# A change to a kernel

A Trainium2 kernel in raw Bass. Each change is traced through the code before it is run; then its result is given, and at the end why.

## The inputs

From the reference program:

~~~python
D_MODEL = 1024
BATCH = 1
SEQ = 1024
DEPTH = 1
CTX_LEN = 256
GRID_W = 64
D_MIX = D_MODEL
W_A = D_MIX // 4
W_B = D_MIX // 4
W_C = D_MIX // 4
W_D = D_MIX - W_A - W_B - W_C
MLSTM_HEADS = 4
MLSTM_HD = W_A // MLSTM_HEADS
MLSTM_CHUNK = 64
SGU_GROUPS = 4
SGU_GD = W_B // SGU_GROUPS
SGU_CHUNK = 128
CONV_WIDTH = 31
CONV_PAD = CONV_WIDTH // 2
S5_P = 16
S5_GROUPS = W_D // S5_P
S5_N = 64
D_FF = -(-8 * D_MODEL // (3 * 256)) * 256
ALPHA = (2 * DEPTH) ** 0.25
BETA = (8 * DEPTH) ** -0.25
LN_EPS = 1e-5
OFF_B = 4 * W_A + 4 * MLSTM_HEADS
OFF_C = OFF_B + 2 * W_B
OFF_D = OFF_C + 2 * W_C
P_IN = OFF_D + W_D
_first_inputs = first_inputs
_narrow_inputs = first_inputs
EPS = 1e-6
CONV_WIDTH_2 = 4
MIX_WIDTH = 2 * D_MODEL
ATT_HEAD_DIM = 64
ATT_WIDTH = MIX_WIDTH // 4
ATT_HEADS = ATT_WIDTH // ATT_HEAD_DIM
Q_BLOCK = 128
SSD_HEAD_DIM = 64
SSD_WIDTH = MIX_WIDTH // 2
SSD_HEADS = SSD_WIDTH // SSD_HEAD_DIM
SSD_GROUPS = 2
SSD_STATE = 128
SSD_CHUNK = 128
DT_MIN = 0.001
def setup_inputs(seed=0):
    out = dict(first_inputs(seed))
    for name, value in second_inputs(seed + 1).items():
        if name != "x":
            out[name + "_2"] = value
    return out
def setup_inputs(seed=0):
    import zlib
    import numpy as np
    out = dict(_drawn_inputs(seed))
    spreads = {}
    factors = {'s5_glu_b': 8.0,
     'norm_g_2': 6.458,
     'q_norm_g_2': 8.0,
     'k_norm_g_2': 8.0,
     'forget_b_2': 8.0,
     'ssd_conv_b_2': 64.0,
     'ssd_dt_bias_2': 2.919,
     'ssd_d_2': 200.0,
     'ssd_norm_g_2': 47.361,
     'lru_conv_b_2': 8.0,
     'lru_w_a_2': 6.585,
     'lru_b_a_2': 200.0,
     'lru_w_x_2': 3.319,
     'lru_b_x_2': 64.0}
    for name, (base, spread) in spreads.items():
        noise = np.random.default_rng([zlib.crc32(name.encode()), seed]).standard_normal(out[name].shape)
        drawn = base * np.exp(spread * noise) if base else spread * noise
        out[name] = jnp.asarray(drawn.astype(out[name].dtype))
    for name, factor in factors.items():
        out[name] = (out[name] * factor).astype(out[name].dtype)
    return out
~~~

## The kernel

This version passes the check below. Parts that the changes do not touch are left out, as marked.

~~~python
import math
from contextlib import ExitStack, contextmanager
import concourse.bass as bass
from concourse import mybir
P = 128
F32 = mybir.dt.float32
ALU = mybir.AluOpType
ACT = mybir.ActivationFunctionType
AX = mybir.AxisListType.X
PSB = 512
D = 1024
KT = D // P
T = 1024
NT = T // P
HALF = 512
TC = 256
NTC = TC // P
W_MIX = D // 4
HEADS, HD = 4, 64
O_Q, O_K, O_V, O_O, O_G = 0, W_MIX, 2 * W_MIX, 3 * W_MIX, 4 * W_MIX
O_B = O_G + 4 * HEADS
O_C = O_B + 2 * W_MIX
O_D = O_C + 2 * W_MIX
P_IN = O_D + W_MIX
CONV_W, CONV_PAD, GRID = 31, 15, 64
ROWS = T // GRID
S5G, S5P, S5N = 16, 16, 64
# ... lines 28 to 31 left out
FT = D_FF // P
ALPHA = 2.0 ** 0.25
# ... lines 34 to 52 left out
class Named:
    def __init__(self, by_name):
        self.by_name = by_name
    def __getattr__(self, name):
        return self.by_name[name]
class Arena:
    def __init__(self, tensor, size):
        self.t, self.size = tensor, size
# ... lines 61 to 76 left out
COL = {}
# ... lines 78 to 80 left out
        COL[_name] = (_at, _n)
# ... lines 82 to 92 left out
BASE = 2048
assert M_SMALL + 300 < BASE
TILE8 = KT * T
X0 = BASE
H0 = X0 + TILE8
C0 = H0 + TILE8
Z0 = C0 + KT * TC
Z_TILES = 12
KC0 = Z0 + Z_TILES * T
# ... lines 102 to 107 left out
WR0 = U5C0 + 2048
# ... lines 109 to 111 left out
def clear_if_used_up(nc, n):
    if used_semaphores[0] + n > N_SEMAPHORES:
        free = sorted(nc.released_uncleared_semaphores)
        with nc.Block() as block:
            @block.gpsimd
            def _(pool):
                first = free[0]
                for a, b in zip(free, free[1:] + [None]):
                    if b != a + 1:
                        pool.sem_clear(range(first, a + 1))
                        first = b
        used_semaphores[0] = 0
def semaphores(nc, S, ctx, prefix, names):
    n = len(names.split())
    if S.group is None:
        clear_if_used_up(nc, n)
    used_semaphores[0] += n
    return Named({n: ctx.enter_context(nc.semaphore(f"{prefix}_{n}")) for n in names.split()})
@contextmanager
def memory(S):
    if S.group is None:
        with ExitStack() as ctx:
            yield ctx
    else:
        yield S.group[0]
@contextmanager
def block_of(nc, S):
    if S.group is None:
        with nc.Block() as block:
            yield block
    else:
        yield S.group[1]
def beside(n_semaphores, *stages):
# ... lines 145 to 153 left out
                S.group = None
    return run
def psum(nc, ctx, name, *shape):
    return ctx.enter_context(nc.psum_tensor(name, [P, *shape], F32))
# ... lines 158 to 177 stand in the diff
                n = 0
                for p, pack in enumerate(PACKS):
                    at = 0
                    for name, k in pack:
# ... lines 182 to 186 left out
                        else:
                            flat = {1: "a -> a", 2: "a b -> (a b)", 3: "a b c -> (a b c)"}[len(a.shape)]
                            v = (a.rearrange(flat) if len(a.shape) > 1 else a).rearrange("(r q) -> r q", q=P)
                            sp.dma_start(rows[at:at + k, p, :], v).then_inc(s.rows, 16)
                            n += 1
                        at += k
                S.n_rows = n
                sp.dma_start(xtok, I["x"].rearrange("b (i p) d -> p (b i) d", p=P)).then_inc(s.xin, 16)
# ... lines 195 to 209 stand in the diff
                for m in (S.ones, S.t_le, S.t_ge, S.t_lt, S.t_gt):
                    pool.memset(m, 1.0).then_inc(s.memset, 1)
                pool.memset(S.mean, 1.0 / D).then_inc(s.memset, 1)
                pool.wait_ge(s.memset, 7)
                pool.affine_select(out=S.ident, in_=S.ident, compare_op=ALU.not_equal, fill=1.0, base=0,
                                   pattern=[[-1, P]], channel_multiplier=1).then_inc(s.masks, 1)
                for m, sign, op in ((S.t_le, 1, ALU.is_ge), (S.t_ge, -1, ALU.is_ge),
                                    (S.t_lt, 1, ALU.is_gt), (S.t_gt, -1, ALU.is_gt)):
                    pool.affine_select(out=m, in_=m, compare_op=op, fill=0.0, base=0, pattern=[[sign, P]],
                                       channel_multiplier=-sign).then_inc(s.masks, 1)
            @block.tensor
            def _(pe):
                pe.wait_ge(s.masks, 5)
                pe.wait_ge(s.rows, 16 * S.n_rows)
# ... lines 224 to 252 stand in the diff
                dve.wait_ge(s.dve, 1)
                for half in (slice(0, 64), slice(64, 128)):
                    nc.vector.memset(S.blk[half, half], 1.0 / 64)
                at = 0
                for p, pack in enumerate(PACKS):
                    k = sum(n for _, n in pack)
                    dve.wait_ge(s.turned, p + 1)
# ... lines 260 to 304 stand in the diff
    with memory(S) as ctx:
# ... lines 306 to 312 stand in the diff
                for j in range(4):
                    sp.dma_start(slots[j], weights(j)).then_inc(loaded[j], 16)
                if irregular:
                    for m in range(4, n_tiles):
                        sp.wait_ge(s.done, halves * (m - 3))
                        sp.dma_start(slots[m % 4], weights(m)).then_inc(loaded[m % 4], 16)
# ... lines 319 to 324 left out
            def _(pe):
                with pe.Fori(0, n_tiles // 4) as i:
                    for j in range(4):
                        pe.wait_ge(loaded[j], i * 16 + 16)
# ... lines 329 to 351 stand in the diff
                    copy_out(nc.scalar, act)
            else:
                @block.vector
                def _(dve):
                    copy_out(nc.vector, dve)
class Chain:
    def __init__(self, engine, sem):
        self.engine, self.sem, self.n = engine, sem, 0
    def __call__(self, ins):
        ins.then_inc(self.sem, 1)
        self.n += 1
        self.engine.wait_ge(self.sem, self.n)
def stage_project_1(nc, I, S):
    w = I["w_in"].rearrange("l (k p) n -> p (l k) n", p=P)
    first = [O_Q, O_Q + P, O_K, O_K + P, O_O, O_O + P, O_B, O_B + P] + [O_C + i * P for i in range(4)]
    funcs = [ACT.Copy] * 4 + [ACT.Sigmoid] * 2 + [ACT.Gelu_apprx_tanh] * 2 + [ACT.Copy] * 2 + [ACT.Sigmoid] * 2
# ... lines 368 to 374 stand in the diff
    wt = A.view(WR0, KT, n_tok)
    wd = A.view(WR0 + KT * n_tok, KT, W_MIX)
    wk = A.view(WR0 + KT * (n_tok + W_MIX), KT, W_MIX)
    w = I["w_in"].rearrange("l (k p) n -> p (l k) n", p=P)
    jobs = []
    for i in range(NT):
        tok = slice(i * P, (i + 1) * P)
        jobs.append((lambda k, tok=tok: S.hT[:, k, tok], lambda k: wt[:, k, 0:272], P, 272, "vg", i))
        jobs.append((lambda k, tok=tok: S.hT[:, k, tok], lambda k: wt[:, k, 272:528], P, 256, "sv", i))
    for i in range(NTC):
        tok = slice(i * P, (i + 1) * P)
        jobs.append((lambda k, tok=tok: S.ctxT[:, k, tok], lambda k: wt[:, k, 0:272], P, 272, "vg", NT + i))
    for j in range(S5L):
        jobs.append((lambda k, j=j: S.hT[:, k, j::S5L], lambda k: wd[:, k, :], P, 256, "s5", j))
    for j in range(S5L):
        jobs.append((lambda k, j=j: S.ctxT[:, k, j::S5L], lambda k: wd[:, k, :], S5CC, 256, "s5c", j))
# ... lines 391 to 407 stand in the diff
                for a, b, off, n in ((0, 256, O_V, 256), (256, 272, O_G, 16), (272, 528, O_B + W_MIX, 256)):
                    sp.dma_start(wt[:, :, a:b], w[:, :, off:off + n]).then_inc(s.wt, 16)
                sp.dma_start(wd, w[:, :, O_D:O_D + W_MIX]).then_inc(s.wd, 16)
                sp.dma_start(wk, w[:, :, O_K:O_K + W_MIX]).then_inc(s.wk, 16)
            @block.tensor
            def _(pe):
                pe.wait_ge(s.wt, 48)
                for n, (sta, mov, rows, cols, kind, _) in enumerate(jobs):
                    if n == 2 * NT + NTC:
# ... lines 417 to 454 stand in the diff
        cut = [slice(0, HALF), slice(HALF, T)]
# ... lines 456 to 461 stand in the diff
                            mm = pe.matmul(ps[:, h, :], S.ones, src(k)[:, cut[h]], start=(k == 0),
                                           stop=(k == n_tiles - 1))
                        mm.then_inc(s.sums, 1)
                for h in range(2):
                    pe.wait_ge(s.squared, n_tiles * (h + 1))
# ... lines 467 to 471 left out
            def _(dve):
# ... lines 473 to 479 left out
                for h in range(2):
                    dve.wait_ge(s.var, h + 1)
                    nc.vector.tensor_scalar(rs[:, cut[h]], ps[:, 2 + h, :], 1.0 / count, eps, ALU.mult, ALU.add)\
                        .then_inc(s.root, 1)
# ... lines 484 to 489 stand in the diff
            @block.scalar
            def _(act):
                for h in range(2):
                    for k in range(n_tiles):
                        if center:
# ... lines 495 to 497 left out
                for h in range(2):
                    act.wait_ge(s.root, h + 1)
                    nc.scalar.activation(rs[:, cut[h]], rs[:, cut[h]], ACT.Sqrt).then_inc(s.inverse, 1)
                for h in range(2):
                    for k in range(n_tiles):
# ... lines 503 to 513 stand in the diff
                nc.vector.memset(pad[:, :, 0:CONV_PAD], 0.0).then_inc(s.pads, 1)
                nc.vector.memset(pad[:, :, CONV_PAD + GRID:], 0.0).then_inc(s.pads, 1)
                for c in range(2):
                    nc.vector.tensor_tensor(pad[:, c * ROWS:(c + 1) * ROWS, CONV_PAD:CONV_PAD + GRID],
                                            S.z[:, 8 + c, :].rearrange("p (r t) -> p r t", r=ROWS),
# ... lines 519 to 521 left out
                for w in range(CONV_W):
                    for c in range(2):
                        src = pad[:, c * ROWS:(c + 1) * ROWS, w:w + GRID]
# ... lines 525 to 528 left out
                        else:
                            dve.wait_ge(s.taps, 2 * (w - 1) + c + 1)
                            nc.vector.scalar_tensor_tensor(out=a, in0=src, scalar=col(S, "conv_w", 2 * w + c),
                                                           in1=a, op0=ALU.mult, op1=ALU.add).then_inc(s.taps, 1)
    def final(act, k, h, cut):
# ... lines 534 to 540 stand in the diff
    ws = A.view(WR0, G, P)
    wsT = A.view(WR0 + 512, G, P)
    bs = A.view(WR0 + 1024, G, P)
    lnw = A.view(WR0 + 1536, W_MIX)
    lnb = A.view(WR0 + 1792, W_MIX)
    st = A.view(WR0 + 2048, NT, 6)
    mv = A.view(WR0 + 2100, NT, 2)
    rs = A.view(WR0 + 2120, NT)
# ... lines 549 to 554 left out
            def _(sp):
                sp.dma_start(ws, I["sgu_w"].rearrange("l g t s -> t (l g) s")).then_inc(s.ws, 16)
                sp.dma_start(bs[0:1, :, :], I["sgu_b"]).then_inc(s.rows, 16)
                sp.dma_start(lnw, I["sgu_ln_w"].broadcast_to([P, W_MIX])).then_inc(s.rows, 16)
                sp.dma_start(lnb, I["sgu_ln_b"].broadcast_to([P, W_MIX])).then_inc(s.rows, 16)
# ... lines 560 to 588 left out
            def _(act):
                act.wait_ge(s.root, 1)
                nc.scalar.activation(rs, rs, ACT.Sqrt).then_inc(s.root, 1)
# ... lines 592 to 620 left out
def stage_mlstm_gates(nc, I, S):
    A = S.arena
    N = NT + NTC
# ... lines 624 to 627 left out
    rows = A.view(C0, N * P)[0:8, :]
    first = A.view(WR0 + 500, 1)[0:8, :]
    with memory(S) as ctx:
# ... lines 631 to 633 left out
        pm = psum(nc, ctx, "mg_m", PSB)
# ... lines 635 to 637 left out
            def _(sp):
                sp.dma_start(bias, I["mlstm_gate_bias"].broadcast_to([P, 16])).then_inc(s.bias, 16)
# ... lines 640 to 679 left out
            def _(act):
                act.wait_ge(s.act, 1)
                nc.scalar.activation(e, e, ACT.Exp).then_inc(s.exped, 1)
                act.wait_ge(s.exped, 1)
                nc.scalar.activation(ln, e, ACT.Ln, bias=1.0).then_inc(s.exped, 1)
                act.wait_ge(s.act, 2)
                nc.scalar.activation(S.expn, S.expn, ACT.Exp, scale=-1.0)
# ... lines 687 to 710 left out
def stage_mlstm(nc, I, S):
    A = S.arena
    N = NT + NTC
# ... lines 714 to 724 left out
    with memory(S) as ctx:
# ... lines 726 to 729 left out
        with block_of(nc, S) as block:
            @block.tensor
            def _(pe):
# ... lines 733 to 755 left out
                for t, (h, o, i) in enumerate(tiles):
                    if t + 1 < len(tiles):
                        scores(t + 1)
                    for d in range(2):
# ... lines 760 to 763 left out
                        for j in range(a // P, b // P):
                            last = j if d == 0 else NT - 1
# ... lines 766 to 799 left out
            def _(dve):
# ... lines 801 to 805 left out
                def divide(h):
                    for d in range(2):
# ... lines 808 to 817 left out
                        else:
                            tmp = S.htmp.rearrange("p c j d -> p (c j) d")
# ... lines 820 to 841 left out
def stage_mlstm_out(nc, I, S):
    A = S.arena
    h = S.htok
    NH = NT * HEADS
# ... lines 846 to 848 left out
    rs = A.view(WR0 + 4200, NH)
    with memory(S) as ctx:
        s = semaphores(nc, S, ctx, "mo", "dve root turned out")
        ps = psum(nc, ctx, "mo_ps", 4, PSB)
# ... lines 853 to 873 left out
            def _(act):
                act.wait_ge(s.root, 1)
                nc.scalar.activation(rs, rs, ACT.Sqrt).then_inc(s.root, 1)
# ... lines 877 to 899 left out
def s5_views(S):
    A = S.arena
    V = Views()
    DT = 2 * KT
    z = Z0 + 6 * T
    V.ca = [A.view(z + i * DT * 9 * S5P, DT, 9 * S5P) for i in range(2)]
# ... lines 906 to 917 left out
    V.T = [A.view(H0, S5G, P), A.view(C0, S5G, P)]
# ... lines 919 to 924 left out
def stage_s5_params(nc, I, S):
    V = s5_views(S)
    A = S.arena
    DT = 2 * KT
    ld, dt, are, aim, x, y, k1, k2, mag, cs, sn, a1, n1, q_re, q_im, w1, w2, w3, u_re, u_im, v_re, v_im, r8, w4 = V.p
    S.s5_r8, S.s5_u = r8, (u_re, u_im)
# ... lines 931 to 1116 left out
def stage_s5(nc, I, S):
    V = s5_views(S)
    A = S.arena
    DT = 2 * KT
# ... lines 1121 to 1176 left out
            def _(act):
                for b in range(4):
                    act.wait_ge(s.out, b + 1)
                    g0 = 8 * (b // 2) + b % 2
                    nc.scalar.activation(
                        V.yc.rearrange("c j (g p) -> c g j p", g=S5G)[:, g0:g0 + 7:2, :, :],
                        po[:, b, :].rearrange("c (g j p) -> c g j p", g=4, j=S5L),
                        ACT.Gelu_apprx_tanh).then_inc(s.gelu, 1)
# ... lines 1185 to 1241 left out
    A = S.arena
# ... lines 1243 to 1246 left out
        ps = psum(nc, ctx, "s7_ps", 4, PSB)
        with block_of(nc, S) as block:
            @block.sync
            def _(sp):
                sp.dma_start(gw, I["s5_glu_w"].rearrange("l (k p) n -> p (l k) n", p=P)).then_inc(s.w, 16)
# ... lines 1252 to 1261 left out
            def _(act):
                for n in range(4):
                    m, h = n // 2, n % 2
                    act.wait_ge(s.done, n + 1)
                    nc.scalar.activation(sig[:, m, h * HALF:(h + 1) * HALF], ps[:, n, :], ACT.Sigmoid,
                                         bias=col(S, "s5_glu_b", m)).then_inc(s.sig, 1)
            @block.vector
            def _(dve):
                for m in range(2):
                    dve.wait_ge(s.sig, 2 * m + 2)
                    nc.vector.tensor_tensor(S.yT[:, 6 + m, :], V.ys[:, m, :], sig[:, m, :], ALU.mult)
# ... lines 1273 to 1277 left out
            def _(sp):
                sp.dma_start(dst, src).then_inc(s.copied, 16)
                sp.wait_ge(s.copied, 16)
# ... lines 1281 to 1287 left out
    def evac(dve, bank, m, h):
        cut = slice(h * HALF, (h + 1) * HALF)
        return dve.scalar_tensor_tensor(out=r[:, m, cut], in0=bank, scalar=S.mod[:, m + 16, 0:1],
                                        in1=S.xT[:, m, cut], op0=ALU.mult, op1=ALU.add)
# ... lines 1292 to 1298 left out
    tmp = S.arena.view(Z0 + TILE8, KT, T)
    rs = S.arena.view(Z0 + 2 * TILE8, T)
# ... lines 1301 to 1305 left out
        ring = Z0 + FT * T
        slots = [S.arena.view(ring + i * KT * P, KT, P) for i in range(4)]
        tmp = [S.arena.view(ring + 4 * KT * P + i * HALF, HALF) for i in range(4)]
        loaded = [s.w0, s.w1, s.w2, s.w3]
        ps = psum(nc, ctx, "f1_ps", 8, PSB)
# ... lines 1311 to 1338 left out
            def _(act):
                with act.Fori(0, FT // 2) as i:
                    for n in range(4):
                        act.wait_ge(s.done, i * 4 + (n + 1))
                        act.wait_ge(s.free, i * 4 + (n + 1))
                        nc.scalar.activation(tmp[n], ps[:, 2 * n, :], ACT.Silu).then_inc(s.silu, 1)
            @block.vector
            def _(dve):
                dve.sem_inc(s.free, 4)
                with dve.Fori(0, FT // 2) as i:
                    for n in range(4):
                        dve.wait_ge(s.silu, i * 4 + (n + 1))
                        nc.vector.tensor_tensor(S.hid[:, i * 2 + n // 2, (n % 2) * HALF:(n % 2 + 1) * HALF],
                                                tmp[n], ps[:, 2 * n + 1, :], ALU.mult).then_inc(s.free, 1)
# ... lines 1353 to 1357 left out
        slots = [S.arena.view(Z0 + FT * T + i * FT * P, FT, P) for i in range(2)]
        loaded = [s.w0, s.w1]
        ps = psum(nc, ctx, "f2_ps", 8, PSB)
        with block_of(nc, S) as block:
            @block.sync
            def _(sp):
                for j in range(2):
                    sp.dma_start(slots[j], w[:, :, bass.ts(j, P)]).then_inc(loaded[j], 16)
                with sp.Fori(1, KT // 2) as i:
                    for j in range(2):
                        sp.wait_ge(s.done, i * 4 + (2 * j - 2))
                        sp.dma_start(slots[j], w[:, :, bass.ts(i * 2 + j, P)]).then_inc(loaded[j], 16)
# ... lines 1370 to 1395 left out
    tmp = S.arena.view(Z0, KT, T)
    rs = S.arena.view(Z0 + TILE8, T)
# ... lines 1398 to 1409 left out
    tmp = S.arena.view(Z0, KT, T)
    rs = S.arena.view(Z0 + TILE8, T)
# ... lines 1412 to 1423 left out
        ps = psum(nc, ctx, f"{name}_ps", 8, PSB)
        views = []
        for _, n in parts:
            views.append(S.arena.view(at, KT, n))
            at += KT * n
        jobs = [(i, q) for i in range(NT) for q in range(len(parts))]
        with block_of(nc, S) as block:
            @block.sync
            def _(sp):
                for (off, n), v in zip(parts, views):
                    sp.dma_start(v, w[:, :, off:off + n]).then_inc(s.w, 16)
# ... lines 1435 to 1445 left out
            def _(act):
                for n, (i, q) in enumerate(jobs):
                    act.wait_ge(s.done, n + 1)
                    evac(nc.scalar, ps[:, n % 8, 0:parts[q][1]], i, q).then_inc(s.free, 1)
# ... lines 1450 to 1453 left out
    def evac(act, bank, i, q):
        out = (v[:, i, :], fd[:, i, 0:ATT_H], fd[:, i, ATT_H:])[q]
        return act.activation(out, bank, ACT.Copy)
    project_tokens(nc, S, "pv", w, [(V_OFF, ATT_W), (F_OFF, ATT_H), (DT_OFF, SSD_H)], FX0, evac)
def stage_att_norm(nc, I, S):
    A = S.arena
# ... lines 1460 to 1462 left out
    rs = A.view(FX0 + 2 * T, 2, T)
# ... lines 1464 to 1468 left out
        pm = psum(nc, ctx, "an_m", 4, PSB)
# ... lines 1470 to 1473 left out
            def _(sp):
                sp.dma_start(fb, I["forget_b_2"].broadcast_to([P, ATT_H])).then_inc(s.bias, 16)
# ... lines 1476 to 1536 left out
    A = S.arena
# ... lines 1538 to 1540 left out
    cb = A.view(FX0, 2, T)
# ... lines 1542 to 1551 left out
        s = semaphores(nc, S, ctx, "at", "rows rowsc masked scores logits m exped turned copied pv out inv")
# ... lines 1553 to 1680 left out
        ps = psum(nc, ctx, "ao_ps", 8, PSB)
        with block_of(nc, S) as block:
            @block.tensor
            def _(pe):
                for n in range(8):
                    m, half = n // 2, n % 2
                    for i in range(4):
                        t = pe.transpose(ps[:, n, i * P:(i + 1) * P], y[:, 4 * half + i, m * P:(m + 1) * P], S.ident)
                    t.then_inc(s.turned, 1)
            @block.vector
            def _(dve):
                for n in range(8):
                    m, cut = n // 2, slice((n % 2) * HALF, (n % 2 + 1) * HALF)
                    dve.wait_ge(s.turned, n + 1)
                    nc.vector.tensor_tensor(mix[:, m, cut], ps[:, n, :], za[:, m, cut], ALU.mult)
def dense_conv(nc, S, name, weights, n_tiles, taps, bias, out, ring_at, pad_at):
    pads = [S.arena.view(pad_at + j * (T + 4), T + 4) for j in range(4)]
    with memory(S) as ctx:
        s = semaphores(nc, S, ctx, name, "w0 w1 w2 w3 bank_free done copied conv taps zero")
        slots = [S.arena.view(ring_at + i * KT * P, KT, P) for i in range(4)]
        loaded = [s.w0, s.w1, s.w2, s.w3]
        ps = psum(nc, ctx, f"{name}_ps", 8, PSB)
# ... lines 1703 to 1753 left out
    at, _ = COL[name]
    return lambda m, w: S.cols[:, bass.ds(m + (at + w * n_tiles), 1)]
def stage_lru(nc, I, S):
    A = S.arena
    w = I["w_in_2"].rearrange("l (k p) n -> p (l k) n", p=P)
    at = QK0
# ... lines 1760 to 1762 left out
    ring = FX0 + 4 * T
    bd = A.view(FX0 + 4 * T, 8, P)
    bat, _ = COL["lru_conv_b_2"]
# ... lines 1766 to 1773 left out
        ps = psum(nc, ctx, "lr_ps", 8, PSB)
        with block_of(nc, S) as block:
            @block.sync
            def _(sp):
                sp.wait_ge(s.zero, 1)
                for n, name in enumerate(("lru_w_a_2", "lru_w_x_2")):
                    for e2 in range(2):
                        sp.dma_start(bd[64 * e2:64 * e2 + 64, 4 * n:4 * n + 4, 64 * e2:64 * e2 + 64],
                                     I[name].rearrange("l (t e) d o -> e d (l t) o", e=2)[e2]).then_inc(s.bd, 16)
# ... lines 1783 to 1849 left out
    A = S.arena
    src, dst = A.view(FD0, 192), A.view(FE0, 192)
# ... lines 1852 to 1856 left out
            def _(dve):
                nc.vector.tensor_copy(dst, src).then_inc(s.moved, 1)
def stage_project_ssd(nc, I, S):
    A = S.arena
    w = I["w_in_2"].rearrange("l (k p) n -> p (l k) n", p=P)
    xc = A.view(XC0, 12, T)
    bat, _ = COL["ssd_conv_b_2"]
# ... lines 1864 to 1871 left out
    with memory(S) as ctx:
        s = semaphores(nc, S, ctx, "st", "silu turned free")
        ps = psum(nc, ctx, "st_ps", 4, PSB)
        jobs = [(m, h) for m in range(10) for h in range(2)]
        with block_of(nc, S) as block:
            @block.scalar
            def _(act):
                for m in range(12):
                    nc.scalar.activation(xc[:, m, :], xc[:, m, :], ACT.Silu).then_inc(s.silu, 1)
# ... lines 1881 to 1891 left out
            def _(dve):
                for n, (m, h) in enumerate(jobs):
                    dve.wait_ge(s.turned, n + 1)
                    dst = xt[:, 4 * h:4 * h + 4, m * P:(m + 1) * P] if m < 8 else \
                        bt[:, 4 * h:4 * h + 4, (m - 8) * P:(m - 7) * P]
                    nc.vector.tensor_copy(dst, ps[:, n % 4, :].rearrange("p (i n) -> p i n", i=4)).then_inc(s.free, 1)
def stage_ssd(nc, I, S):
    A = S.arena
# ... lines 1900 to 1905 left out
    at = XC0
# ... lines 1907 to 1931 left out
            def _(sp):
                for dst, name in ((dtb, "ssd_dt_bias_2"), (alog, "ssd_a_log_2"), (dsk, "ssd_d_2")):
                    sp.dma_start(dst, I[name].broadcast_to([P, SSD_H])).then_inc(s.in_, 16)
# ... lines 1935 to 2088 left out
def stage_out(nc, I, S):
    A = S.arena
# ... lines 2091 to 2097 left out
    with memory(S) as ctx:
        s = semaphores(nc, S, ctx, "fo", "x w0 w1 done copied o0 o1 o2 o3")
        sent = [s.o0, s.o1, s.o2, s.o3]
        ps = psum(nc, ctx, "fo_ps", 8, PSB)
        jobs = [(q, i) for q in range(2) for i in range(NT)]
# ... lines 2103 to 2132 left out
            def _(act):
                for n, (q, i) in enumerate(jobs):
                    act.wait_ge(s.done, n + 1)
                    if n >= 4:
                        act.wait_ge(sent[n % 4], 16 * (n // 4))
                    nc.scalar.activation(ot[:, n % 4, :], ps[:, n % 8, :], ACT.Copy).then_inc(s.copied, 1)
def build(nc, I, out, upto=99, dumps=()):
    used_semaphores[0] = 0
    with ExitStack() as ctx:
        S = Views()
        S.group = None
        arena = ctx.enter_context(nc.sbuf_tensor("arena", [P, SIZE], F32))
        A = S.arena = Arena(arena, SIZE)
        S.ident, S.ones, S.mean, S.t_le, S.t_ge, S.t_lt, S.t_gt, S.blk = (
            A.view(m, P) for m in (M_IDENT, M_ONES, M_MEAN, M_TLE, M_TGE, M_TLT, M_TGT, M_BLK))
        S.cols = A.view(M_COLS, N_COLS)
        S.mod = A.view(M_MOD, 48, 2)
        S.cs = A.view(M_CS, KT, 2)
        S.sc1 = A.view(M_SC1, KT, 2)
        S.sc2 = A.view(M_SC2, KT)
        S.small = A.view(M_SMALL, 300)
        S.x_w, S.x_b, S.h_w, S.h_b = (A.view(M_WX + 8 * i, KT) for i in range(4))
        S.xT = A.view(X0, KT, T)
        S.hT = A.view(H0, KT, T)
        S.ctxT = A.view(C0, KT, TC)
        S.yT = S.hT
        S.z = A.view(Z0, Z_TILES, T)
        S.kc = A.view(KC0, 2, TC)
        S.vt = A.view(VT0, (NT + NTC) * HEADS, HD + 1)
        S.gates = A.view(GT0, NT + NTC, 16)
        S.sv = A.view(SV0, NT, W_MIX)
        S.u5 = A.view(U50, S5G, S5L, S5P)
        S.u5c = A.view(U5C0, S5G, S5L, S5P)
        S.a = A.view(M_SMALL, NT + NTC, 8)
        S.expn = A.view(M_SMALL + 80, NT, 8)
        S.M = [A.view(H0 + d * T, T)[0:8, :] for d in range(2)]
        S.htok = A.view(Z0 + 10 * T, NT * HEADS, HD).rearrange("p (i h) d -> p i h d", h=HEADS)
        S.htmp = A.view(C0, 8, HD).rearrange("p (c j) d -> p c j d", c=2)
        S.hid = A.view(Z0, FT, T)
        S.crow = A.view(C0, T)[0:ATT_H, :]
        S.out = out
        S.kept = [nc.dram_tensor(f"kept_{i}", (P, TILE8), F32, kind="Internal").ap() for i in range(2)]
        for n, stage in enumerate(STAGES):
            if n < upto:
                stage(nc, I, S)
        for i, (d, at, n) in enumerate(dumps):
            with nc.semaphore(f"dump{i}") as sd, nc.Block() as block:
                @block.sync
# ... lines 2181 to 2187 stand in the diff
          stage_lru, stage_keep_dt, stage_project_ssd, stage_ssd, stage_out]
_OUT = (1, T, D)
def kernel(**inputs):
    import numpy as _np
# ... lines 2192 to 2202 left out
~~~

## The check

Each version is built for the chip and then run in the instruction-level simulator with its race detector on. The run must end, and the outputs must be finite and agree with the reference within bounds. A version can fail by a data race, a semaphore race, a deadlock, NaN or inf, wrong values, a read of memory that it has not written, or a refusal by the build. The simulator fills memory that was never written with NaN and refuses most reads of bytes that still belong to an earlier tile. The race detector takes semaphore waits and drains, with what follows from them, as order. Queue order serves between TensorE's matmuls and transposes, except in the row-tile case below; on another engine it does not order a compute instruction's write after an earlier compute instruction's read, whatever the distance. It also counts as data races, when nothing orders them, two engines on one PSUM bank and 32-partition quadrant, reads included; two matmuls from different row tiles of one tiling mode into one bank and quadrant; and two Pool instructions in which different Q7 cores both read or both write the same 16 partitions, the cores being counted from each operand's start partition. A wait on an engine's compute instruction covers its earlier compute instructions. Most reads of SBUF or PSUM bytes last written under another tensor's name are refused, padding included.

## Change 1, to the kernel above

~~~diff
--- before.py
+++ after.py
@@ -158,20 +158,70 @@
 def col(S, name, i=0, n=1, parts=slice(0, P)):
     at, _ = COL[name]
     return S.cols[parts, at + i:at + i + n]
+MOD_N = 6 * D // HALF
+MOD_H = 2 * D // HALF
+class Modulation:
+    def __init__(self, nc, S, ctx, name, first, last, ring, rows):
+        self.nc, self.S, self.chunks, self.ring, self.rows = nc, S, list(range(first, last)), ring, rows
+        self.n = len(self.chunks)
+        slots = " ".join(f"w{i}" for i in range(len(ring)))
+        self.s = semaphores(nc, S, ctx, name, slots + " done rowc turned")
+        self.loaded = [self.s.by_name[f"w{i}"] for i in range(len(ring))]
+        self.ps = psum(nc, ctx, f"{name}_ps", 2, PSB)
+        self.turns = psum(nc, ctx, f"{name}_t", PSB)
+    def load(self, engine, w, n):
+        r = len(self.ring)
+        if n >= r:
+            engine.wait_ge(self.s.done, n - r + 1)
+        m = self.chunks[n]
+        engine.dma_start(self.ring[n % r], w[:, :, m * HALF:(m + 1) * HALF]).then_inc(self.loaded[n % r], 16)
+    def products(self, pe):
+        r, s = len(self.ring), self.s
+        def turn(n):
+            pe.wait_ge(s.rowc, n + 1)
+            for j in range(4):
+                at = 2 * (4 * n + j)
+                t = pe.transpose(self.turns[:, at:at + 2], self.rows[n % 2][:, j * P:(j + 1) * P],
+                                 self.S.ident[0:2, 0:2])
+            t.then_inc(s.turned, 1)
+        for n in range(self.n):
+            pe.wait_ge(self.loaded[n % r], 16 * (n // r + 1))
+            if n >= 2:
+                pe.wait_ge(s.rowc, n - 1)
+            for k in range(KT):
+                mm = pe.matmul(self.ps[0:2, n % 2, :], self.S.cs[:, k, :], self.ring[n % r][:, k, :],
+                               start=(k == 0), stop=(k == KT - 1))
+            mm.then_inc(s.done, 1)
+            if n:
+                turn(n - 1)
+        turn(self.n - 1)
+    def finish(self, dve):
+        s = self.s
+        for n in range(self.n):
+            dve.wait_ge(s.done, n + 1)
+            if n >= 2:
+                dve.wait_ge(s.turned, n - 1)
+            self.nc.vector.tensor_copy(self.rows[n % 2], self.ps[0:2, n % 2, :]).then_inc(s.rowc, 1)
+        dve.wait_ge(s.turned, self.n)
+        at, _ = COL["b_mod"]
+        a, m = 4 * self.chunks[0], 4 * self.n
+        return self.nc.vector.tensor_tensor(
+            self.S.mod[:, a:a + m, :], self.turns[:, 0:2 * m].rearrange("p (a b) -> p a b", b=2),
+            self.S.cols[:, at + a:at + a + m].unsqueeze(2).broadcast_to([P, m, 2]), ALU.add)
 def stage_constants(nc, I, S):
     with memory(S) as ctx:
-        s = semaphores(nc, S, ctx, "c", "memset masks rows xin cin turned bank_free cols act silu mod_w0 mod_w1 mod_w2 "
-                                     "slot_free mod_mm dve h")
+        s = semaphores(nc, S, ctx, "c", "memset masks rows xin cin turned h_out x_out cols silu dve")
         A = S.arena
         xtok = A.view(Z0, NT, D)
         ctok = A.view(Z0 + NT * D, NTC, D)
-        rows = A.view(H0, 3, P)
-        ring = [A.view(Z0 + (NT + NTC) * D + i * 4096, KT, 512) for i in range(3)]
-        mod_w = [s.mod_w0, s.mod_w1, s.mod_w2]
-        n_mod = 6 * D // 512
-        ps = psum(nc, ctx, "c_turn", 6, PSB)
-        pm = psum(nc, ctx, "c_mod", PSB)
-        n_rows_dma = 0
+        rows = A.view(Z0 + 10 * D, 3, P)
+        ring = [A.view(Z0 + 11 * D + i * KT * HALF, KT, HALF) for i in range(4)]
+        mod_rows = [A.view(Z0 + 28 * D + i * HALF, HALF)[0:2, :] for i in range(2)]
+        md = Modulation(nc, S, ctx, "ca", 0, MOD_H, ring, mod_rows)
+        B = 4
+        ps = psum(nc, ctx, "c_turn", B, PSB)
+        w_mod = I["w_mod"].rearrange("l (k p) n -> p (l k) n", p=P)
+        turns = [(k, src, n0, n) for k in range(KT) for src, n0, n in ((xtok, 0, 4), (xtok, 4, 4), (ctok, 0, 2))]
         with block_of(nc, S) as block:
             @block.sync
             def _(sp):
@@ -195,15 +245,16 @@
                 sp.dma_start(ctok, I["ctx"].rearrange("b (i p) d -> p (b i) d", p=P)).then_inc(s.cin, 16)
             @block.scalar
             def _(act):
-                for m in range(n_mod):
-                    if m >= 3:
-                        act.wait_ge(s.slot_free, m - 2)
-                    act.dma_start(ring[m % 3], I["w_mod"].rearrange("l (k p) n -> p (l k) n", p=P)[
-                        :, :, m * 512:m * 512 + 512]).then_inc(mod_w[m % 3], 16)
-                    if m == 2:
-                        act.wait_ge(s.cols, 3)
-                        nc.scalar.activation(S.cs[:, :, 0], col(S, "c", 0, 8), ACT.Silu).then_inc(s.silu, 1)
-                        nc.scalar.activation(S.cs[:, :, 1], col(S, "c_ctx", 0, 8), ACT.Silu).then_inc(s.silu, 1)
+                for n in range(md.n):
+                    md.load(act, w_mod, n)
+                act.wait_ge(s.cols, 3)
+                nc.scalar.activation(S.cs[:, :, 0], col(S, "c", 0, 8), ACT.Silu).then_inc(s.silu, 1)
+                nc.scalar.activation(S.cs[:, :, 1], col(S, "c_ctx", 0, 8), ACT.Silu).then_inc(s.silu, 1)
+                for b, (k, src, n0, n) in enumerate(turns):
+                    if src is xtok:
+                        act.wait_ge(s.turned, 3 + b + 1)
+                        nc.scalar.activation(S.xT[:, k, n0 * P:(n0 + n) * P], ps[:, (3 + b) % B, 0:n * P], ACT.Copy,
+                                             scale=ALPHA).then_inc(s.x_out, 1)
             @block.gpsimd
             def _(pool):
                 pool.memset(S.ident, 0.0).then_inc(s.memset, 1)
@@ -224,29 +275,19 @@
                 for p, pack in enumerate(PACKS):
                     k = sum(n for _, n in pack)
                     pe.transpose(ps[:, p, 0:k], rows[0:k, p, :], S.ident[0:k, 0:k]).then_inc(s.turned, 1)
+                pe.wait_ge(s.silu, 2)
+                md.products(pe)
                 pe.wait_ge(s.xin, 16)
                 pe.wait_ge(s.cin, 16)
-                b = 3
-                for k in range(KT):
-                    for src, dst_tiles in ((xtok, 4), (xtok, 8), (ctok, 2)):
-                        n0 = {4: 0, 8: 4, 2: 0}[dst_tiles]
-                        n1 = {4: 4, 8: 8, 2: 2}[dst_tiles]
-                        if b >= 6:
-                            pe.wait_ge(s.bank_free, b - 5)
-                        for i in range(n0, n1):
-                            t = pe.transpose(ps[:, b % 6, (i - n0) * P:(i - n0 + 1) * P],
-                                             src[:, i, k * P:(k + 1) * P], S.ident)
-                        t.then_inc(s.turned, 1)
-                        b += 1
-                pe.wait_ge(s.silu, 2)
-                for m in range(n_mod):
-                    pe.wait_ge(mod_w[m % 3], 16 * (m // 3 + 1))
-                    for j in range(4):
-                        for k in range(KT):
-                            mm = pe.matmul(pm[:, (4 * m + j) * 2:(4 * m + j) * 2 + 2],
-                                           ring[m % 3][:, k, j * P:(j + 1) * P], S.cs[:, k, :],
-                                           start=(k == 0), stop=(k == KT - 1))
-                    mm.then_inc(s.slot_free, 1)
+                for b, (k, src, n0, n) in enumerate(turns):
+                    old = b - B
+                    if old >= 0:
+                        pe.wait_ge(s.h_out, old + 1)
+                        pe.wait_ge(s.x_out, sum(1 for t in turns[:old + 1] if t[1] is xtok))
+                    for i in range(n):
+                        t = pe.transpose(ps[:, (3 + b) % B, i * P:(i + 1) * P],
+                                         src[:, n0 + i, k * P:(k + 1) * P], S.ident)
+                    t.then_inc(s.turned, 1)
             @block.vector
             def _(dve):
                 nc.vector.memset(S.blk, 0.0).then_inc(s.dve, 1)
@@ -260,45 +301,49 @@
                     nc.vector.tensor_copy(S.cols[:, at:at + k], ps[:, p, 0:k]).then_inc(s.cols, 1)
                     at += k
                 dve.wait_ge(s.cols, 3)
-                nc.vector.memset(S.small[:, 0:1], 0.0).then_inc(s.bank_free, 3)
-                b = 3
-                for k in range(KT):
-                    for n in (4, 8, 2):
-                        dve.wait_ge(s.turned, b + 1)
-                        if n == 2:
-                            dst, w = S.ctxT[:, k, :], TC
-                        else:
-                            dst, w = S.xT[:, k, (n - 4) * P:n * P], HALF
-                        nc.vector.tensor_copy(dst, ps[:, b % 6, 0:w]).then_inc(s.bank_free, 1)
-                        b += 1
-                dve.wait_ge(s.slot_free, n_mod)
-                at, _ = COL["b_mod"]
-                nc.vector.tensor_tensor(S.mod, pm[:, 0:96].rearrange("p (a b) -> p a b", b=2),
-                                        S.cols[:, at:at + 48].unsqueeze(2).broadcast_to([P, 48, 2]),
-                                        ALU.add).then_inc(s.dve, 1)
+                md.finish(dve).then_inc(s.dve, 1)
                 dve.wait_ge(s.dve, 2)
                 nc.vector.tensor_scalar(S.sc1, S.mod[:, 8:16, :], 1.0, None, ALU.add).then_inc(s.dve, 1)
+                dve.wait_ge(s.dve, 3)
+                for b, (k, src, n0, n) in enumerate(turns):
+                    dve.wait_ge(s.turned, 3 + b + 1)
+                    if src is ctok:
+                        dst, q = S.ctxT[:, k, :], 1
+                    else:
+                        dst, q = S.hT[:, k, n0 * P:(n0 + n) * P], 0
+                    nc.vector.tensor_scalar(dst, ps[:, (3 + b) % B, 0:n * P], S.sc1[:, k, q:q + 1],
+                                            S.mod[:, k, q:q + 1], ALU.mult, ALU.add).then_inc(s.h_out, 1)
+def stage_mod_rest(nc, I, S):
+    A = S.arena
+    with memory(S) as ctx:
+        s = semaphores(nc, S, ctx, "cc", "dve")
+        ring = [A.view(KC0 + i * KT * HALF, KT, HALF) for i in range(2)] + [A.view(WR0 + 4 * KT * P, KT, HALF)]
+        md = Modulation(nc, S, ctx, "cb", MOD_H, MOD_N, ring,
+                        [A.view(WR0 + 8 * KT * P + i * HALF, HALF)[0:2, :] for i in range(2)])
+        w_mod = I["w_mod"].rearrange("l (k p) n -> p (l k) n", p=P)
+        with block_of(nc, S) as block:
+            @block.gpsimd
+            def _(pool):
+                for n in range(md.n):
+                    md.load(pool, w_mod, n)
+            @block.tensor
+            def _(pe):
+                md.products(pe)
+            @block.vector
+            def _(dve):
+                md.finish(dve).then_inc(s.dve, 1)
+                dve.wait_ge(s.dve, 1)
                 nc.vector.tensor_scalar(S.sc2, S.mod[:, 32:40, 0], 1.0, None, ALU.add).then_inc(s.dve, 1)
                 w, b = col(S, "ln1_w", 0, KT), col(S, "ln1_b", 0, KT)
                 nc.vector.tensor_scalar(S.x_w, w, ALPHA, None, ALU.mult)
                 nc.vector.tensor_scalar(S.x_b, b, ALPHA, None, ALU.mult)
-                dve.wait_ge(s.dve, 4)
+                dve.wait_ge(s.dve, 2)
                 nc.vector.tensor_tensor(S.h_w, w, S.sc2, ALU.mult)
                 nc.vector.tensor_tensor(S.h_b, b, S.sc2, ALU.mult).then_inc(s.dve, 1)
-                dve.wait_ge(s.dve, 5)
+                dve.wait_ge(s.dve, 3)
                 nc.vector.tensor_tensor(S.h_b, S.h_b, S.mod[:, 24:32, 0], ALU.add)
-                dve.wait_ge(s.dve, 4)
-                dve.wait_ge(s.bank_free, 3 + 3 * KT)
-                for k in range(KT):
-                    nc.vector.tensor_scalar(S.hT[:, k, :], S.xT[:, k, :], S.sc1[:, k, 0:1], S.mod[:, k, 0:1],
-                                            ALU.mult, ALU.add).then_inc(s.h, 1)
-                    nc.vector.tensor_scalar(S.ctxT[:, k, :], S.ctxT[:, k, :], S.sc1[:, k, 1:2],
-                                            S.mod[:, k, 1:2], ALU.mult, ALU.add)
-                for k in range(KT):
-                    dve.wait_ge(s.h, k + 1)
-                    nc.vector.tensor_scalar(S.xT[:, k, :], S.xT[:, k, :], ALPHA, None, ALU.mult)
 def dense(nc, S, name, weights, n_tiles, kt, moving, width, evac, ring_at, evac_engine="scalar",
-          irregular=False):
+          irregular=False, banks=8):
     halves = max(1, width // HALF)
     w = min(width, HALF)
     assert n_tiles % 4 == 0
@@ -306,7 +351,7 @@
         s = semaphores(nc, S, ctx, name, "w0 w1 w2 w3 bank_free done")
         slots = [S.arena.view(ring_at + i * kt * P, kt, P) for i in range(4)]
         loaded = [s.w0, s.w1, s.w2, s.w3]
-        ps = psum(nc, ctx, f"{name}_ps", 8, PSB)
+        ps = psum(nc, ctx, f"{name}_ps", banks, PSB)
         with block_of(nc, S) as block:
             @block.sync
             def _(sp):
@@ -329,23 +374,23 @@
                         for h in range(halves):
                             pe.wait_ge(s.bank_free, i * (4 * halves) + (halves * j + h + 1))
                             for k in range(kt):
-                                mm = pe.matmul(ps[:, 2 * j + h, 0:w], slots[j][:, k, :],
+                                mm = pe.matmul(ps[:, (2 * j + h) % banks, 0:w], slots[j][:, k, :],
                                                moving(k)[:, h * w:(h + 1) * w],
                                                start=(k == 0), stop=(k == kt - 1))
                             mm.then_inc(s.done, 1)
             def copy_out(engine, e):
-                e.sem_inc(s.bank_free, 4 * halves)
+                e.sem_inc(s.bank_free, banks // 2 * halves)
                 if irregular:
                     for m in range(n_tiles):
                         for h in range(halves):
                             e.wait_ge(s.done, halves * m + h + 1)
-                            evac(engine, ps[:, 2 * (m % 4) + h, 0:w], m, h).then_inc(s.bank_free, 1)
+                            evac(engine, ps[:, (2 * (m % 4) + h) % banks, 0:w], m, h).then_inc(s.bank_free, 1)
                     return
                 with e.Fori(0, n_tiles // 4) as i:
                     for j in range(4):
                         for h in range(halves):
                             e.wait_ge(s.done, i * (4 * halves) + (halves * j + h + 1))
-                            evac(engine, ps[:, 2 * j + h, 0:w], i * 4 + j, h).then_inc(s.bank_free, 1)
+                            evac(engine, ps[:, (2 * j + h) % banks, 0:w], i * 4 + j, h).then_inc(s.bank_free, 1)
             if evac_engine == "scalar":
                 @block.scalar
                 def _(act):
@@ -368,7 +413,7 @@
     def evac(act, bank, m, h):
         return act.activation(S.z[:, m, h * HALF:(h + 1) * HALF], bank, funcs[m])
     dense(nc, S, "p1", lambda m: w[:, :, first[m]:first[m] + P], Z_TILES, KT, lambda k: S.hT[:, k, :], T, evac,
-          WR0, irregular=True)
+          WR0, irregular=True, banks=4)
 def stage_project_tokens_1(nc, I, S):
     A = S.arena
     n_tok = W_MIX + 16 + W_MIX
@@ -391,17 +436,8 @@
     for m in range(2):
         jobs.append((lambda k, m=m: wk[:, k, m * P:(m + 1) * P], lambda k: S.ctxT[:, k, :], P, TC, "kc", m))
     with memory(S) as ctx:
-        s = semaphores(nc, S, ctx, "t1", "wt wd wk done by_dve by_act")
-        ps = psum(nc, ctx, "t1_ps", 8, PSB)
-        freed = []
-        n_act = n_dve = 0
-        for j in jobs:
-            if j[4] == "sv":
-                n_act += 1
-                freed.append((s.by_act, n_act))
-            else:
-                n_dve += 1
-                freed.append((s.by_dve, n_dve))
+        s = semaphores(nc, S, ctx, "t1", "wt wd wk done free")
+        ps = psum(nc, ctx, "t1_ps", 4, PSB)
         with block_of(nc, S) as block:
             @block.sync
             def _(sp):
@@ -417,38 +453,34 @@
                         pe.wait_ge(s.wd, 16)
                     if kind == "kc":
                         pe.wait_ge(s.wk, 16)
-                    if n >= 8:
-                        pe.wait_ge(*freed[n - 8])
+                    if n >= 4:
+                        pe.wait_ge(s.free, n - 3)
                     for k in range(KT):
-                        mm = pe.matmul(ps[0:rows, n % 8, 0:cols], sta(k), mov(k), start=(k == 0), stop=(k == KT - 1))
+                        mm = pe.matmul(ps[0:rows, n % 4, 0:cols], sta(k), mov(k), start=(k == 0), stop=(k == KT - 1))
                     mm.then_inc(s.done, 1)
+            @block.vector
+            def _(dve):
+                nc.vector.memset(S.vt[:, :, HD:HD + 1], 1.0)
             @block.scalar
             def _(act):
                 for n, (_, _, rows, cols, kind, i) in enumerate(jobs):
+                    act.wait_ge(s.done, n + 1)
+                    b = ps[0:rows, n % 4, 0:cols]
                     if kind == "sv":
-                        act.wait_ge(s.done, n + 1)
-                        nc.scalar.activation(S.sv[:, i, :], ps[:, n % 8, 0:cols], ACT.Gelu_apprx_tanh)\
-                            .then_inc(s.by_act, 1)
-            @block.vector
-            def _(dve):
-                nc.vector.memset(S.vt[:, :, HD:HD + 1], 1.0)
-                for n, (_, _, rows, cols, kind, i) in enumerate(jobs):
-                    if kind == "sv":
-                        continue
-                    dve.wait_ge(s.done, n + 1)
-                    b = ps[0:rows, n % 8, 0:cols]
-                    if kind == "vg":
-                        nc.vector.tensor_copy(S.vt[:, i * HEADS:(i + 1) * HEADS, 0:HD],
-                                              b[:, 0:256].rearrange("p (h d) -> p h d", h=HEADS))
-                        c = nc.vector.tensor_copy(S.gates[:, i, :], b[:, 256:272])
+                        c = nc.scalar.activation(S.sv[:, i, :], b, ACT.Gelu_apprx_tanh)
+                    elif kind == "vg":
+                        nc.scalar.activation(S.vt[:, i * HEADS:(i + 1) * HEADS, 0:HD],
+                                             b[:, 0:256].rearrange("p (h d) -> p h d", h=HEADS), ACT.Copy)
+                        c = nc.scalar.activation(S.gates[:, i, :], b[:, 256:272], ACT.Copy)
                     elif kind == "s5":
-                        c = nc.vector.tensor_copy(S.u5[:, :, i, :], b.rearrange("p (g q) -> p g q", g=S5G))
+                        c = nc.scalar.activation(S.u5[:, :, i, :], b.rearrange("p (g q) -> p g q", g=S5G), ACT.Copy)
                     elif kind == "s5c":
-                        c = nc.vector.tensor_copy(S.u5c[0:rows, :, i, :], b.rearrange("p (g q) -> p g q", g=S5G))
+                        c = nc.scalar.activation(S.u5c[0:rows, :, i, :], b.rearrange("p (g q) -> p g q", g=S5G),
+                                                 ACT.Copy)
                     else:
-                        c = nc.vector.tensor_copy(S.kc[:, i, :], b)
-                    c.then_inc(s.by_dve, 1)
-def normalize(nc, S, name, src, n_tiles, count, eps, center, tmp, rs, final):
+                        c = nc.scalar.activation(S.kc[:, i, :], b, ACT.Copy)
+                    c.then_inc(s.free, 1)
+def normalize(nc, S, name, src, n_tiles, count, eps, center, tmp, rs, final, source=None, scale_after=None):
     with memory(S) as ctx:
         s = semaphores(nc, S, ctx, name, "sums centered squared var root inverse scaled")
         ps = psum(nc, ctx, f"{name}_ps", 4, PSB)
@@ -456,6 +488,8 @@
         with block_of(nc, S) as block:
             @block.tensor
             def _(pe):
+                if source:
+                    pe.wait_ge(*source)
                 for h in range(2):
                     if center:
                         for k in range(n_tiles):
@@ -484,6 +518,8 @@
                     dve.wait_ge(s.inverse, h + 1)
                     nc.vector.reciprocal(rs[:, cut[h]], rs[:, cut[h]]).then_inc(s.scaled, 1)
                     dve.wait_ge(s.scaled, (n_tiles + 1) * h + 1)
+                    if scale_after:
+                        dve.wait_ge(*scale_after)
                     for k in range(n_tiles):
                         nc.vector.tensor_tensor(src(k)[:, cut[h]], src(k)[:, cut[h]], rs[:, cut[h]], ALU.mult)\
                             .then_inc(s.scaled, 1)
@@ -503,11 +539,11 @@
                         act.wait_ge(s.scaled, (n_tiles + 1) * h + k + 2)
                         final(act, k, h, cut[h])
 def stage_conv(nc, I, S):
-    pad = S.arena.view(WR0, 2 * ROWS, GRID + 2 * CONV_PAD)
-    acc = S.arena.view(WR0 + 2 * ROWS * (GRID + 2 * CONV_PAD), 2, T)
-    tmp = S.arena.view(WR0 + 2 * ROWS * (GRID + 2 * CONV_PAD) + 2 * T, 3, T)
-    with memory(S) as ctx:
-        s = semaphores(nc, S, ctx, "cv", "pads gated taps")
+    pad = S.arena.view(X0, 2 * ROWS, GRID + 2 * CONV_PAD)
+    acc = S.arena.view(X0 + 2 * ROWS * (GRID + 2 * CONV_PAD), 2, T)
+    tmp = S.arena.view(X0 + 2 * ROWS * (GRID + 2 * CONV_PAD) + 2 * T, 3, T)
+    with memory(S) as ctx:
+        s = semaphores(nc, S, ctx, "cv", "pads taps")
         with block_of(nc, S) as block:
             @block.vector
             def _(dve):
@@ -534,7 +570,7 @@
         nc.scalar.activation(S.yT[:, 4 + k, cut], acc[:, k, cut], ACT.Silu, bias=col(S, "conv_ln_b", k),
                              scale=col(S, "conv_ln_w", k))
     normalize(nc, S, "cn", lambda k: acc[:, k, :], 2, W_MIX, LN_EPS, True, lambda k: tmp[:, k, :], tmp[:, 2, :],
-              final)
+              final, source=(s.taps, 2 * CONV_W))
 def stage_sgu(nc, I, S):
     A = S.arena
     G, GD = 4, 64
@@ -2181,7 +2217,8 @@
                 def _(sp):
                     sp.dma_start(d, A.view(at, n)).then_inc(sd, 16)
                     sp.wait_ge(sd, 16)
-STAGES = [stage_constants, stage_keep_x, stage_project_1, stage_project_tokens_1, stage_conv, stage_sgu,
+STAGES = [stage_constants, beside(40, stage_project_1, stage_keep_x, stage_mod_rest),
+          beside(40, stage_project_tokens_1, stage_conv), stage_sgu,
           stage_s5_params, stage_s5, stage_s5_glu, stage_mlstm_gates, stage_mlstm, stage_mlstm_out,
           stage_back_x, stage_w_out_1, stage_ffn_in, stage_ffn_out,
           stage_keep_x2, stage_rms, stage_project_att, stage_project_att_tokens, stage_att_norm, stage_attention,
~~~

### Trace

1. The hunks in order.
 - New `Modulation`: 2 + 1 PSUM banks, ring slots, `rows[n%2]`, semaphores `w*`, `done`, `rowc`, `turned`.
 - `stage_constants`: `rows`, `ring` and `mod_rows` move within Z0. `c_turn` shrinks to B = 4 banks. New semaphores `h_out` and `x_out`.
 - Its scalar block: 4 loads, two Silu, then `S.xT` from `c_turn`.
 - Its tensor block: `md.products`, then 24 transpose groups.
 - Its vector block: `md.finish`, `sc1`, then `hT` and `ctxT` from `c_turn`.
 - New `stage_mod_rest`: chunks 4 to 11, ring in KC0 and WR0, loads on gpsimd.
 - `dense`: parameter `banks`; `stage_project_1` takes 4.
 - Tokens stage: 4 banks, one `free`, all evacuation on scalar.
 - `normalize`: `source`, `scale_after`. `stage_conv`: buffers move to X0, `gated` goes, `source` is passed.
 - `STAGES`: two `beside` groups.

2. `Modulation` counts. `MOD_H` = 2048/512 = 4 and `MOD_N` = 12.
 - Constants have n = 0..3 and a ring of 4, so `load` never waits. The rest has n = 0..7 and a ring of 3; load 3 waits `done` >= 1, load 7 waits `done` >= 5, which is product 4, the last user of slot 1.
 - Product 2 waits `rowc` >= 1, the copy out of bank 0; product 7 waits `rowc` >= 6, the copy n = 5.
 - Copy n = 2 waits `turned` >= 1, turn 0, the reader of `rows[0]`. Turn 0 is issued after product 1 and needs `rowc` >= 1, given by copy 0, which waits only `done` >= 1. No cycle appears. The last turn is followed by `dve.wait_ge(s.turned, self.n)`, which orders the read of `turns`.

3. Are the new matmul shapes right? `S.cs[:, k, :]` is [128, 2] stationary, the ring slice is [128, 512] moving, and the output is `self.ps[0:2, n % 2, :]`, one full bank. The transpose takes [2, 128] to [128, 2] with `ident[0:2, 0:2]`, the same form as the pack transposes. Columns 8n..8n+7 reach 64 at most. `mod[:, a:a+m, :]` has a = 0, m = 16, then a = 16, m = 32, together 48. The values match the old layout.

4. Space in constants. `rows` is Z0+10D to Z0+10D+384; the ring runs from 11D to 27D; `mod_rows` from 28D to 29D. None overlap with `xtok` (0 to 8D) or `ctok` (8D to 10D). The arena's `SIZE` is left out, so its bound cannot be formed. PSUM is 2 + 1 + 4 = 7 banks.

5. Reuse of `c_turn` banks by the first turns. The packs fill banks 0, 1, 2 and DVE reads them into `S.cols`. Group b = 0 writes bank 3, b = 1 writes bank 0, b = 2 bank 1, b = 3 bank 2, with no `h_out` wait. Can PE overwrite bank 0 before DVE reads it? PE passes `pe.wait_ge(s.silu, 2)` first, and scalar gave that only after `act.wait_ge(s.cols, 3)`. That wait closes it.

6. Reuse from b = 4 on. At b = 4, `old` = 0: `h_out` >= 1 and `x_out` >= 1. At b = 6, `old` = 2 is a `ctok` group: `h_out` >= 3, `x_out` >= 2. At b = 23, `old` = 19: `h_out` >= 20, and `x_out` >= 14 (six whole triples give 12, then two `xtok` groups). PE never overwrites a bank that either reader still needs.

7. The two readers of one bank. Scalar, for b = 0:
 `act.wait_ge(s.turned, 3 + b + 1)` then `nc.scalar.activation(S.xT[...], ps[:, (3 + b) % B, 0:n * P], ACT.Copy, ...)`, which is turned >= 4 and bank 3, columns 0..511, 128 partitions.
 Vector, for b = 0: `dve.wait_ge(s.turned, 3 + b + 1)` then `tensor_scalar(dst, ps[:, (3 + b) % B, 0:n * P], ...)`, which is turned >= 4, bank 3, the same columns and partitions.
 Does anything order them? Scalar in this loop waits only on `s.turned`; before it, on `s.cols`. Vector waits only on `s.turned`; before it, on `s.turned`, `s.cols`, `s.dve`, `md`'s `done` and `turned`. `x_out` and `h_out` are waited on by PE alone. At b = 0 no PE wait involves either. So ScalarE and VectorE may read bank 3 at once.

8. Could an indirect order through PE close it? At b = 4 PE needs `h_out` >= 1 and `x_out` >= 1, so group 4 follows both readers of group 0, but does not place one before the other. For b = 12 both are again released by the same increment, turned reaching 16, on bank 15 % 4 = 3. At b = 22, the last `xtok` group, both wait turned >= 26 on bank 1. All 16 `xtok` groups have the pair unordered. Neighbouring groups use different banks, so those do not matter.

9. Is a read against a read a fault? The Trainium skill's PSUM page states that any two of the engines on one bank × quadrant at once raise `PSUM_COLLISION`, ScalarE read with VectorE read included, with wrong data for the readers. The check counts it too. In the old code DVE alone read `c_turn` and `hT` was made from SBUF, so this pair is new.

10. `dense` with 4 banks. Step n waits `bank_free` >= n + 1 and the initial increment is 4//2*2 = 4, so step 4 needs one evacuation, of bank 0, which it writes. Step 23 needs 20 evacuations. Banks 8 with halves 2 still give 8, with halves 1 give 4. Sound.

11. First `beside`. PSUM is 4 + 3 = 7. KC0 ring slots take 8192 floats; `kc` 512, `vt` 2600, `gates` 160, `sv` 2048, and `u5` and `u5c` of 2048 each put WR0 near KC0 + 9416, past them. The third slot starts at WR0 + 4096, where the four `dense` slots end. Rows start at WR0 + 8192, where that slot ends. The reads of `xT` by the copy touch none of these.

12. Second `beside`. PSUM is 4 + 4 = 8. Conv buffers are 3008 + 2048 + 3072 = 8128 of X0's 8192. The conv's `final` writes `S.yT[:, 4 + k]`, which is `hT`, still read by token matmuls: are they ordered? Every token job is waited for by scalar through `act.wait_ge(s.done, n + 1)`, and `final` runs on scalar, placed later if the group keeps stage order; the lines of `beside` are left out. PE's `source` wait is `taps` >= 62, the 31 × 2 taps. Whether an omitted line used `gated` cannot be seen. Token reuse `free` >= n - 3 gives job n - 4.

13. Weighing. The counts, shapes and reuse waits hold as far as printed. The fault met first is in the first stage: ScalarE and VectorE both read `c_turn`'s bank (3 + b) % 4, released by the same `s.turned` value, and no wait separates them, on any schedule. The forecast is a report of a PSUM bank conflict as a data race, at the first `xtok` group.

Verdict before the run: it fails with a data race (chance of passing: 4 in 100).

### Result

The version failed with a data race.

~~~text
PsumBankConflict: PSUM bank conflict (core 0): Activation READ(c_turn) and the earlier DVE READ(c_turn) both use PSUM bank 6, partitions 0-31, and nothing orders them: the earlier instruction is DVE instruction #13 and engine Activation is only synchronized with DVE instructions through #10.
Prior Instruction I-355 : DVE TensorScalarPtr wait:S[c_turned]>=4 out=[dt.float32@arena_set+10240:[[52800, 128], [1, 512]]] in=[dt.float32@c_turn_set+1536:[[2048, 128], [1, 512]], dt.float32@arena_set+1414:[[52800, 128], [1, 1]], dt.float32@arena_set+1302:[[52800, 128], [1, 1]]] op0=AluOpType.mult reverse0=False op1=AluOpType.add reverse1=False apply_transpose=False is_tensor_scalar_addr=False is_scalar_tensor_tensor=False is_tensor_tensor_scan=False negate_second_output=False  update:S[c_h_out]++1
Current Instruction I-90 : ACT Activation wait:S[c_turned]>=4 out=[dt.float32@arena_set+2048:[[52800, 128], [1, 512]]] in=[dt.float32@c_turn_set+1536:[[2048, 128], [1, 512]], 0, 1.189207115002721, 0] func=ActivationFunctionType.Copy  update:S[c_x_out]++1
~~~

## Trying a fix

Step 7 found this fault. The message names its pair for b = 0: I-355 on DVE and I-90 on Activation both wait `turned` >= 4 and read `c_turn` at +1536, which is PSUM bank 6. Scalar can wait on `h_out` instead.

~~~diff
--- before.py
+++ after.py
@@ -253,5 +253,5 @@
                 for b, (k, src, n0, n) in enumerate(turns):
                     if src is xtok:
-                        act.wait_ge(s.turned, 3 + b + 1)
+                        act.wait_ge(s.h_out, b + 1)
                         nc.scalar.activation(S.xT[:, k, n0 * P:(n0 + n) * P], ps[:, (3 + b) % B, 0:n * P], ACT.Copy,
                                              scale=ALPHA).then_inc(s.x_out, 1)
~~~

DVE increments `h_out` once per group, `ctok` included, so b + 1 proves that group b was written and read by DVE. PE reuses the bank only after `x_out`, so DVE's next read of it also follows the scalar read. DVE waits on no `x_out` directly, and PE needs only older groups, so no cycle forms. The remaining risk lies in the two `beside` groups, which the first fault kept from running and whose code is partly left out. Chance of passing: 83 in 100.

The patched version stopped with an error in the simulator.

~~~text
RuntimeError: Attempt to update semaphore #128 an_eps but it's being used by a software dma
~~~

### A second try, on top of the first

The bank conflict is gone, and a fault that it hid now shows. The message names semaphore #128, `an_eps` of `stage_att_norm`, which an engine updates while the simulator still counts it as one of a software DMA. DMAs issued from gpsimd are software DMAs. The change adds the only printed ones: `md.load(pool, w_mod, n)` in `stage_mod_rest`, eight loads over `w0`, `w1` and `w2` of `cb`. `semaphores` hands released numbers out again, and `clear_if_used_up` resets only their values. So #128 was likely one of those three. The weight loads must carry no software mark onto a reused number. The constants stage issues the same loads from scalar, so `Modulation` needs no edit. Sync is the better place here, since scalar evacuates the products of `stage_project_1`.

~~~diff
--- before.py
+++ after.py
@@ -323,8 +323,8 @@
         w_mod = I["w_mod"].rearrange("l (k p) n -> p (l k) n", p=P)
         with block_of(nc, S) as block:
-            @block.gpsimd
-            def _(pool):
+            @block.sync
+            def _(sp):
                 for n in range(md.n):
-                    md.load(pool, w_mod, n)
+                    md.load(sp, w_mod, n)
             @block.tensor
             def _(pe):
~~~

Sync DMAs are hardware ones, so `w0` to `w2` stay ordinary semaphores. On sync the loads likely follow those of `stage_project_1` and the copy of x. The former wait only for `done` up to 16 of 24, and no earlier stage needs the modulation, so no cycle forms. Slot reuse still waits on `done`, and no space or semaphore is added. The risk is a software DMA in a left-out line, or a later fault still hidden. Chance of passing: 85 in 100.

The patched version passed the check.

The pass confirms both patches together. The first cures the bank conflict: ScalarE now reads each `xtok` bank after VectorE, giving up the overlap. DVE could wait on `x_out` instead. The second moves the eight loads to sync, behind its earlier work, and gives up the gpsimd queue. That #128 was one of `cb`'s semaphores was inferred partly from left-out lines. The patched version was not run on a chip.

## Why change 1 failed

The deciding rule stands in the check's text: two different engines on one bank and quadrant conflict when nothing orders them, reads included; the Trainium skill's PSUM page says the same of accesses at once. Before the change, DVE alone read `c_turn`, and `hT` was made from SBUF.

The second fault has its own rule, given by the simulator's error: a semaphore that the simulator counts as used by a software DMA may not take this update. The message names neither the software DMA nor what made the update. Before the change, the modulation loads were issued from scalar.

On a chip the first result would be at risk if the reads overlap: the page reports `PSUM_COLLISION` and wrong data for ScalarE reads against VectorE reads.

The trace in hindsight. The forecast was right. Step 7 decided it, by setting the two `s.turned` waits side by side, and step 8 excluded an indirect order through PE.

The trace did not foresee the second fault. Step 1 noted the loads on gpsimd, and step 2 counted their waits, but no step asked what kind of DMA that queue issues or what becomes of its semaphores when their numbers are handed out again.

Step 1 is wrong on two buffers: `rows` comes from H0, and `mod_rows` is new. Only `ring` moves within Z0. Step 4 used the new places, so nothing rested on this.

Step 4 left the arena bound open. The message prints a row of 52800 floats; with Z0 = 20480, `mod_rows` ends at 20480 + 29 × 1024 = 50176, so it fits.

Step 11 placed WR0 by sizes partly in left-out lines. Step 12 rested on the unseen lines of `beside` and on possible users of `gated`. The pass of the patched version supports both in the simulator.

To carry over. When a change gives a PSUM bank a second reading engine, look for an order between the two reads where they share a quadrant, by a wait or a chain of waits; semaphores that both report only to the PE writer order the reuse of the bank, not the two reads. When it moves DMAs to gpsimd, look also at who reuses their semaphores later.
